# A change to a kernel

A Trainium2 kernel in raw Bass. Each change is traced through the code before it is run; then its result is given, and at the end why.

## The inputs

From the reference program:

~~~python
D_MODEL = 1024
BATCH = 1
SEQ = 1024
DEPTH = 1
CONV_W = D_MODEL // 2
N_HEADS = 8
HEAD_DIM = (D_MODEL - CONV_W) // N_HEADS
ATTN_W = N_HEADS * HEAD_DIM
IN_COLS = 3 * CONV_W + 3 * ATTN_W
CONV_K = 3
D_FF = 2816
PLE_DIM = 256
DILATED_PAIRS = ((128, 1), (512, 4), (2048, 16))
BLOCK = 128
EPS = 1e-6
CHUNK = 64
Q_BLOCK = 128
HEAD_DIM_2 = 64
MIX_WIDTH = D_MODEL
A_WIDTH = MIX_WIDTH // 2
B_WIDTH = MIX_WIDTH - A_WIDTH
A_HEADS = A_WIDTH // HEAD_DIM_2
B_HEADS = B_WIDTH // HEAD_DIM_2
KV_LATENT = 128
IDX_HEADS = 4
IDX_DIM = 32
TOPK_MAX = 256
NUM_BUCKETS = 32
MAX_DISTANCE = 128
ROPE_BASE = 10000.0
RMS_EPS = 1e-6
GN_EPS = 1e-5
FFN_HIDDEN = ((-(-(8 * D_MODEL) // 3) + 255) // 256) * 256
IN_SIZES = [A_WIDTH, KV_LATENT, IDX_HEADS * IDX_DIM, IDX_DIM, IDX_HEADS,
            B_WIDTH, B_WIDTH, B_WIDTH, B_WIDTH]
IN_WIDTH = sum(IN_SIZES)
IN_OFFSETS = [int(o) for o in np.cumsum(IN_SIZES)[:-1]]
_drawn_inputs = setup_inputs
def setup_inputs(seed=0):
    out = dict(first_inputs(seed))
    for name, value in second_inputs(seed + 1).items():
        if name != "x":
            out[name + "_2"] = value
    return out
def setup_inputs(seed=0):
    import zlib
    import numpy as np
    out = dict(_drawn_inputs(seed))
    spreads = {}
    factors = {'conv_b': 8.0,
     'ffn_conv_b': 8.0,
     'g_ple': 7.038,
     'norm1_w_2': 4.484,
     'q_norm_w_2': 8.0,
     'k_norm_w_2': 8.0,
     'kv_norm_w_2': 8.0,
     'rel_bias_2': 8.0,
     'ret_gn_w_2': 8.0,
     'ret_gn_b_2': 8.0,
     'norm2_w_2': 5.919}
    for name, (base, spread) in spreads.items():
        noise = np.random.default_rng([zlib.crc32(name.encode()), seed]).standard_normal(out[name].shape)
        drawn = base * np.exp(spread * noise) if base else spread * noise
        out[name] = __import__('jax').numpy.asarray(drawn.astype(out[name].dtype))
    for name, factor in factors.items():
        out[name] = (out[name] * factor).astype(out[name].dtype)
    return out
~~~

## The kernel

This version passes the check below. Parts that the changes do not touch are left out, as marked.

~~~python
from contextlib import ExitStack
import concourse.bass as bass
from concourse import mybir
ALU = mybir.AluOpType
ACT = mybir.ActivationFunctionType
F32 = mybir.dt.float32
F32R = mybir.dt.float32r
I32 = mybir.dt.int32
NEG = -1.0e30
T = 1024
NH = 8
GROUPS = [(0, 5), (5, 10), (10, 14), (14, 18), (18, 22)]
# ... lines 13 to 24 left out
MATS = [("ident", 128), ("perm", 128), ("adm", 128), ("sel", 128), ("col1", 5)]
# ... lines 26 to 31 left out
class Prog:
    def __init__(self, nc, sems):
        self.sems = sems
        self.eng = {"V": nc.vector, "A": nc.scalar, "T": nc.tensor, "G": nc.gpsimd, "S": nc.sync}
# ... lines 36 to 38 left out
    def wait(self, e, *toks):
        for t in toks:
            if t is None:
                continue
            if isinstance(t, list):
                self.wait(e, *t)
                continue
            s, v = t
            if self.seen[e].get(s, 0) < v:
                self.seen[e][s] = v
                self.eng[e].wait_ge(self.sems[s], v)
    def do(self, e, fn, *toks):
        self.wait(e, *toks)
        self.n[e] += 1
        fn(self.eng[e]).then_inc(self.sems[e], 1)
        return (e, self.n[e])
    def mm(self, fn, *toks):
        self.wait("T", *toks)
        self.last = fn(self.eng["T"])
    def mark(self):
        if self.last is not None:
            self.n["T"] += 1
            self.last.then_inc(self.sems["T"], 1)
            self.last = None
        return ("T", self.n["T"])
    def dma(self, e, s, fn, *toks):
        self.wait(e, *toks)
        self.n[s] += 16
        fn(self.eng[e]).then_inc(self.sems[s], 16)
        return (s, self.n[s])
class Ring:
    def __init__(self, n):
        self.n, self.clock, self.free, self.since = n, n, [[] for _ in range(n)], list(range(n))
    def take(self, k=1):
        at = [i for i in range(0, self.n, k) if all(self.free[j] is not None for j in range(i, i + k))]
        assert at, "buffers still held"
        i = min(at, key=lambda i: max(self.since[i:i + k]))
        w = []
        for j in range(i, i + k):
            w += self.free[j]
            self.free[j] = None
        return i, w
    def give(self, i, *toks, k=1):
        for j in range(i, i + k):
            assert self.free[j] is None
            self.free[j] = list(toks)
            self.since[j] = self.clock
            self.clock += 1
def build(nc, d):
    ctx = ExitStack()
    used = set()
    def sbt(stack, name, shape, dt=F32):
        assert name not in used
        used.add(name)
        return stack.enter_context(nc.sbuf_tensor(name, shape, dt))
    DS = ["w0", "w1", "w2", "cst", "col", "x0", "x1", "x2", "x3", "x4", "x5", "x6", "x7", "y0", "y1", "y2", "y3", "y4", "y5", "y6", "y7", "z0", "z1", "t0", "t1", "sp", "rb", "rl", "out"]
    sems = {s: ctx.enter_context(nc.semaphore("s_" + s)) for s in list("VATG") + DS}
    P = Prog(nc, sems)
    PS = ctx.enter_context(nc.psum_tensor("PS", [128, 4096], F32))
    PB = Ring(8)
    def ps(b, n=512):
        return PS[:, 512 * b:512 * b + n]
    Hh = sbt(ctx, "Hh", [128, 8, T], F32R)
    Hl = sbt(ctx, "Hl", [128, 8, T], F32R)
    Wr = sbt(ctx, "Wr", [128, 3, 1024])
# ... lines 104 to 106 left out
    rr = sbt(ctx, "rr", [128, T])
    K1 = sbt(ctx, "K1", [128, 4, 512])
    cols = sbt(ctx, "cols", [128, NCOL])
    mats = sbt(ctx, "mats", [128, NMAT])
    sml = sbt(ctx, "sml", [128, 512])
    K1R = Ring(4)
    def col(name, j=0):
        return cols[:, COL[name] + j:COL[name] + j + 1]
# ... lines 115 to 118 left out
    ident = mat("ident")
    gq1, gq2 = sml[:, 100:101], sml[:, 101:102]
    ident = mat("ident")
    gq1, gq2 = sml[:, 100:101], sml[:, 101:102]
# ... lines 123 to 144 left out
    def load_unit():
# ... lines 146 to 153 left out
        raw_t[u] = P.dma("S", f"w{s}", lambda e: e.dma_start(Wr[:, s, 0:w], ap), raw_free.get(u - 3))
    def conv_unit():
# ... lines 156 to 161 left out
        a = P.do("A", lambda e: e.activation(Wh[:, s, 0:w], Wr[:, s, 0:w], ACT.Copy), raw_t[u], w_free.get(u - 3))
# ... lines 163 to 166 left out
    def use_unit():
        u = ws["use"]
        ws["use"] += 1
        while ws["conv"] <= min(u + 1, len(units) - 1) and (ws["conv"] < 3 or ws["conv"] - 3 in w_free):
            conv_unit()
            load_unit()
        assert ws["conv"] > u
        return u, u % 3, cv_t[u]
# ... lines 175 to 181 stand in the diff
    def run_later(n):
# ... lines 183 to 193 stand in the diff
    def tk_of(xt, k, half):
        if not isinstance(xt, dict):
            return xt
        return xt[k, half] if (k, half) in xt else xt[k]
    def dense(nk, xh, xl, xt, consumer, halves=(0, 1), ticks=True):
        u, s, wt = use_unit()
        for half in halves:
            pend = len(later)
            b, bw = PB.take()
            for k in range(nk):
                xk = tk_of(xt, k, half)
                for n, (wa, xa) in enumerate(((Wl, xh), (Wh, xl), (Wh, xh))):
                    P.mm(lambda e, b=b, wa=wa, xa=xa, k=k, half=half, n=n: e.matmul(
                        ps(b), wa[:, s, 128 * k:128 * k + 128], xa(k, half),
                        start=(k == 0 and n == 0), stop=(k == nk - 1 and n == 2)), wt, bw, xk)
                if ticks and k % 3 == 2:
                    tick()
            tok = P.mark()
            run_later(pend)
            consumer(half, b, tok)
            if ticks:
                tick()
        done_unit(u, tok)
    def hk(t):
        return lambda k, half: t[:, k, 512 * half:512 * half + 512]
    Hhk, Hlk = hk(Hh), hk(Hl)
    def dense_tok(xt, consumer):
        flush()
        banks = [PB.take() for _ in range(8)]
        for kg in range(4):
            u, s, wt = use_unit()
            for i in range(8):
# ... lines 226 to 232 left out
                if kg == 3:
                    consumer(i, b, P.mark())
            done_unit(u, P.mark())
    class Sum:
        def __init__(self, eng="G"):
            self.t, self.first, self.eng = None, True, eng
        def add(self, x, sl, tok, fast=False):
            key = (sl.start, sl.stop)
            if key not in self.done:
                self.done[key] = P.do("A", lambda e: e.activation(acc[:, sl], x, ACT.Square), tok, self.prev)
# ... lines 243 to 245 left out
            a = P.do("A", lambda e: e.activation(K1[:, i, 0:n], x, ACT.Square), tok, w)
            g = P.do("V" if fast else self.eng, lambda e: e.tensor_tensor(acc[:, sl], acc[:, sl], K1[:, i, 0:n], ALU.add),
# ... lines 248 to 257 left out
    def rnorm(j, toks):
# ... lines 259 to 262 left out
        t = P.mark()
        acc_free["t"] = t
        a = P.do("A", lambda e: e.activation(sml[:, 104:112], ps(b, 8), ACT.Sqrt, bias=col("eps6")), t, t_cols,
                 rn_free["t"])
        PB.give(b, a)
        v = P.do("V", lambda e: e.reciprocal(sml[:, 112:120], sml[:, 104:112]), a, rn_free["t"])
# ... lines 269 to 277 left out
    def split(dh, dl, src, tok, w, eng="V"):
# ... lines 279 to 281 left out
    def norm_to_h(X, gname, rn, xtok, hw, tiles=range(8), give=True):
        b, rt = rn
        out = {}
        for half in range(2):
            sl = slice(512 * half, 512 * half + 512)
            for k in tiles:
                i, w = K1R.take()
                v = P.do("V", lambda e, k=k, i=i, half=half, sl=sl: e.scalar_tensor_tensor(
                    out=K1[:, i, :], in0=X(k)[:, sl], scalar=col(gname, k), in1=ps(b + half), op0=ALU.mult, op1=ALU.mult),
                    rt, xtok(k, half), w)
                a, l = split(Hh[:, k, sl], Hl[:, k, sl], K1[:, i, :], v, hw, eng="V" if k % 3 == 0 else "G")
# ... lines 293 to 297 left out
    hn = Ring(3)
    def headnorm(half, b, tok, out, gcol, one=False):
        i, w = K1R.take()
        sq = K1[:, i, :]
        nh, cj = (1, 3) if one else (2, 1)
        a0 = P.do("A", lambda e: e.activation(out, ps(b), ACT.Copy), tok)
        a = P.do("A", lambda e: e.activation(sq, ps(b), ACT.Square), tok, w)
        PB.give(b, a)
        res = {}
        def second():
            z, zw = hn.take()
            s0 = 128 + 16 * z
            b2, bw = PB.take()
            for t4 in range(4):
                P.mm(lambda e, t4=t4: e.matmul(PS[:, 512 * b2 + nh * t4:512 * b2 + nh * t4 + nh],
                                               sq[:, 128 * t4:128 * t4 + 128], mat("col1", cj, nh),
                                               start=True, stop=True), bw, a, t_cst)
            t = P.mark()
            a2 = P.do("A", lambda e: e.activation(sml[:, s0:s0 + 4 * nh], ps(b2, 4 * nh), ACT.Sqrt, bias=col("eps6")),
                      t, t_cols, zw)
            PB.give(b2, a2)
            v = P.do("V", lambda e: e.reciprocal(sml[:, s0 + 8:s0 + 8 + 4 * nh], sml[:, s0:s0 + 4 * nh]), a2, zw)
            def third():
                r = sml[:, s0 + 8:s0 + 8 + 4 * nh].rearrange("p (h n) -> p h n", n=1)
                a3 = P.do("A", lambda e: e.activation(sq.rearrange("p (h n) -> p h n", h=4 * nh),
                                                      r.to_broadcast([128, 4 * nh, 128 // nh]), ACT.Copy), v, t)
                hn.give(z, a3)
                def fourth():
                    b3, bw = PB.take()
                    for t4 in range(4):
                        P.mm(lambda e, t4=t4: e.transpose(PS[:, 512 * b3 + 128 * t4:512 * b3 + 128 * t4 + 128],
                                                          sq[:, 128 * t4:128 * t4 + 128], ident), bw, a3)
                    t = P.mark()
                    K1R.give(i, t)
                    v2 = P.do("V", lambda e: e.scalar_tensor_tensor(out=out, in0=out, scalar=gcol, in1=ps(b3),
                                                                    op0=ALU.mult, op1=ALU.mult), t, a0)
                    PB.give(b3, v2)
                    res["t"] = v2
                later.append(fourth)
            later.append(third)
        later.append(second)
        return res
    stX = ExitStack()
    X = sbt(stX, "X1", [128, 8, T])
    xt = {}
    for half in range(2):
        sl = slice(512 * half, 512 * half + 512)
        for k in range(8):
            n = 8 * half + k
            xt[k, half] = P.dma("S", f"x{k}" if half == 0 else f"y{k}",
                                lambda e, k=k, sl=sl: e.dma_start(X[:, k, sl], d["xT"][k][:, sl]))
    t_cols = P.dma("S", "col", lambda e: e.dma_start(cols[:, :], d["cols"]))
    t_cst = P.dma("S", "cst", lambda e: e.dma_start(mats[:, :], d["mats"]))
    t_gq = P.do("V", lambda e: e.tensor_scalar(gq1, col("q_norm_g"), 0.125, None, ALU.mult), t_cols)
    t_gq = P.do("V", lambda e: e.tensor_scalar(gq2, col("q_norm_w_2"), 0.125, None, ALU.mult), t_cols)
    for _ in range(3):
        load_unit()
    sm = new_sum("V")
    for half in range(2):
        sl = slice(512 * half, 512 * half + 512)
        for k in range(8):
            sm.add(X[:, k, sl], sl, xt[k, half])
    ht = norm_to_h(lambda k: X[:, k, :], "g_mix", rnorm(0, list(sm.done.values())), lambda k, half: xt[k, half], None)
    x_dead = [ht[7, 1], ht[6, 1]]
    stX.close()
    stM = ExitStack()
# ... lines 364 to 374 stand in the diff
    qk_t = []
    for e in "VAGT":
        P.wait(e, x_dead)
    for n in range(8):
        dst, g = (KT, col("k_norm_g")) if n < 4 else (QT, gq1)
        def cons(half, b, tok, dst=dst, g=g, n=n):
            qk_t.append(headnorm(half, b, tok, dst[:, n % 4, 512 * half:512 * half + 512], g))
        dense(8, Hhk, Hlk, ht, cons)
    flush()
    v_t = []
    def cons_v(i, b, tok):
        a = P.do("A", lambda e: e.activation(Vt[:, i, :], ps(b), ACT.Copy), tok)
        PB.give(b, a)
        v_t.append(a)
# ... lines 389 to 395 stand in the diff
            if pre:
                pre(s)
            h, i = steps[s]
            W = 128 * (i + 1)
            nb = 1 if W <= 512 else 2
            b, bw = PB.take(nb)
# ... lines 402 to 405 left out
            t = P.mark()
            p, pw = pp.take()
            bap, bt, brel = bias(h, i, W)
            v = P.do("V", lambda e: e.tensor_tensor_reduce(
                out=PPb[:, p, 0:W], in0=PS[:, 512 * b:512 * b + W], in1=bap, scale=-1.0, scalar=3.0e38,
                op0=ALU.add, op1=ALU.min, accum_out=mnb[:, s % 64:s % 64 + 1]), t, bt, pw)
            PB.give(b, v, k=nb)
            brel(v)
            a = P.do("A", lambda e: e.activation(PPb[:, p, 0:W], PPb[:, p, 0:W], ACT.Exp, bias=mnb[:, s % 64:s % 64 + 1],
                                                 scale=-1.0, accum_out=sxb[:, s % 64:s % 64 + 1]), v)
            q[s] = (W, nb, p, a)
        def stage1(s):
            W, nb, p, a = q[s]
            h, i = steps[s]
            b, bw = PB.take(nb)
            for c in range(i + 1):
                P.mm(lambda e, c=c: e.transpose(PS[:, 512 * b + 128 * c:512 * b + 128 * c + 128],
                                                PPb[:, p, 128 * c:128 * c + 128], ident), bw, a, t_cst)
            t = P.mark()
            pp.give(p, t)
            r = P.do("V", lambda e: e.reciprocal(rxb[:, s % 64:s % 64 + 1], sxb[:, s % 64:s % 64 + 1]), a)
            k, kw = pt.take()
            tt = []
            for c in range(nb):
                w = min(512, W - 512 * c)
                src = ps(b + c, w)
                dst = PTb[:, k, 512 * c:512 * c + w]
                if c == 0:
                    tt.append(P.do("A", lambda e, dst=dst, src=src: e.activation(dst, src, ACT.Copy), t, kw))
                else:
                    tt.append(P.do("V", lambda e, dst=dst, src=src: e.tensor_copy(dst, src), t, kw))
            PB.give(b, *tt, k=nb)
            q[s] = (k, tt, r)
        def stage2(s):
            h, i = steps[s]
            k, tt, r = q.pop(s)
            b, bw = PB.take()
            for c in range(i + 1):
                va, vt = vv(h, c)
                P.mm(lambda e, c=c, va=va: e.matmul(ps(b, 64), PTb[:, k, 128 * c:128 * c + 128], va,
                                                    start=(c == 0), stop=(c == i)), bw, tt, vt)
            t = P.mark()
            pt.give(k, t)
            oap, ow = out(h, i)
            v = P.do("V", lambda e: e.tensor_scalar(oap, ps(b, 64), rxb[:, s % 64:s % 64 + 1], None, ALU.mult), t, r, ow)
            PB.give(b, v)
# ... lines 452 to 464 stand in the diff
        if h < 8:
            tb[h] = P.dma("S", "t0", lambda e: e.dma_start(rr[:, :], d["T1"][h]), tb["free"])
    load_tb(0)
    steps = [(h, i) for h in range(8) for i in range(8)]
    def qk1(h, i, c, w):
        r = slice(64 * (h % 2), 64 * (h % 2) + 64)
        return QT[r, h // 2, 128 * i:128 * i + 128], KT[r, h // 2, c:c + w], [x["t"] for x in qk_t]
    def bias1(h, i, W):
# ... lines 473 to 476 left out
        return rr[:, T - W:T], tb[h], rel
# ... lines 478 to 481 left out
    def ya(h):
        return YX[:, :] if h < 2 else QT[:, h // 2 - 1, :]
    def out1(h, i):
        return ya(h).rearrange("p (i n) -> p i n", i=8)[:, i, 64 * (h % 2):64 * (h % 2) + 64], [P.mark()]
    bg.append(attention(steps, (PP, PT, mn, sx, rx), qk1, bias1,
# ... lines 487 to 514 stand in the diff
            v = P.do("V", lambda e: e.tensor_tensor(YC[:, z, sl], ps(b), YC[:, z, sl], ALU.mult), tok, st["y"])
            PB.give(b, v)
            a = smc.add(YC[:, z, sl], sl, v)
            if half:
                t = P.dma("S", f"z{z}", lambda e: e.dma_start(d["yscr"][j], YC[:, z, :]), v)
                st["yc"][z] = [t, a]
                yc_t.append(t)
        dense(8, Hhk, Hlk, ht, cons_c)
        dense(8, Hhk, Hlk, ht, cons_x)
        dense(8, Hhk, Hlk, ht, cons_b)
    win_done = P.mark()
    rn = rnorm(4, list(smc.done.values()))
    yh_c = {}
    for pair in (0, 2):
        for j in (pair, pair + 1):
            z = j % 2
            yh_c["t", j] = P.dma("S", f"z{z}", lambda e, j=j, z=z: e.dma_start(YC[:, z, :], d["yscr"][j]),
                                 yc_t, st["yc"][z])
        part = norm_to_h(lambda k: YC[:, k % 2, :], "g_out_conv", rn, lambda k, half: yh_c["t", k], win_done,
                         (pair, pair + 1), give=(pair == 2))
        st["yc"] = [[part[pair, 0], part[pair, 1]], [part[pair + 1, 0], part[pair + 1, 1]]]
# ... lines 536 to 539 left out
    for i in range(8):
        for q4 in range(4):
            k, w = K1R.take()
            src = ya(2 * q4).rearrange("p (i n) -> p i n", i=8)[:, i, :]
            a = P.do("A", lambda e, i=i, k=k, q4=q4, src=src: e.activation(
                K1[:, k, 0:128], src, ACT.Square, accum_out=sml[:, 4 * i + q4:4 * i + q4 + 1]), yall, w)
            K1R.give(k, a)
    v = P.do("V", lambda e: e.tensor_reduce(sml[:, 80:88], sml[:, 0:32].rearrange("p (i n) -> p i n", i=8),
                                            mybir.AxisListType.X, ALU.add), a)
    a = P.do("A", lambda e: e.activation(sml[:, 88:96], sml[:, 80:88], ACT.Sqrt, bias=col("eps6"), scale=1.0 / 512), v, t_cols)
    v = P.do("V", lambda e: e.reciprocal(sml[:, 80:88], sml[:, 88:96]), a)
    def tok_to_h(srcs, i, j0, w, scale, gain, eng="V", hw=None):
        b, bw = PB.take()
        for c in range(4):
            P.mm(lambda e, c=c: e.transpose(PS[:, 512 * b + 128 * c:512 * b + 128 * c + 128], srcs[c], ident),
                 bw, w, t_cst)
        t = P.mark()
        pv = ps(b).rearrange("p (c n) -> p c n", c=4)
        k, kw = K1R.take()
        tmp = K1[:, k, 0:512].rearrange("p (c n) -> p c n", c=4)
        if gain is not None:
            v = P.do("V", lambda e: e.tensor_tensor(tmp, pv, gain, ALU.mult), t, kw)
        else:
            v = P.do("V", lambda e: e.tensor_copy(tmp, pv), t, kw)
# ... lines 564 to 570 left out
    for i in range(8):
        srcs = [ya(2 * q4).rearrange("p (i n) -> p i n", i=8)[:, i, :] for q4 in range(4)]
        for q4 in range(4):
            src = srcs[q4]
            if q4 % 2:
                v2 = P.do("V", lambda e, i=i, src=src: e.tensor_scalar(src, src, sml[:, 80 + i:81 + i], None, ALU.mult), v0)
            else:
                a2 = P.do("A", lambda e, i=i, src=src: e.activation(src, src, ACT.Copy, scale=sml[:, 80 + i:81 + i]), v0)
        t, a3, l3 = tok_to_h(srcs, i, 4, [v2, a2], None, ga, hw=win_done, eng="G" if i % 2 else "V")
# ... lines 580 to 582 left out
        for half in range(2):
            yh[j, half] = yat[half]
    rr_free["t"] = tb["free"]
    stM.close()
    mix_dead = [t, a3, yat[1], yat[0]] + list(yh_c.values())
    def out_proj(name, src, srct, yh, dead):
        st = ExitStack()
        X = sbt(st, name, [128, 8, T])
# ... lines 591 to 593 left out
        for m in range(8):
            def cons(half, b, tok, m=m):
                sl = slice(512 * half, 512 * half + 512)
                v = P.do("V", lambda e: e.tensor_tensor(X[:, m, sl], ps(b), X[:, m, sl], ALU.add), tok, xt[m])
                PB.give(b, v)
                sm.add(X[:, m, sl], sl, v, m >= 6)
                xo[m, half] = v
            dense(8, Hhk, Hlk, yh, cons)
        return st, X, sm, xo, P.mark()
    def ffn(X, gname, xo, sm, hdone, conv, last):
        ht = norm_to_h(lambda k: X[:, k, :], gname, rnorm(0, list(sm.done.values())), lambda k, half: xo[k, half], hdone)
        st = ExitStack()
# ... lines 606 to 621 left out
                        a = P.do("A", lambda e: e.activation(GB[:, z, 2 + 512 * half:514 + 512 * half], ps(b), ACT.Copy),
                                 tok, gbf[z], zp)
                        PB.give(b, a)
                        if half:
                            v = P.do("V", lambda e: e.tensor_scalar(SG[:, :], GB[:, z, 2:T + 2], col("ffn_conv_w", 44 + f),
                                                                    col("ffn_conv_b", f), ALU.mult, ALU.add), a, s["sg"])
                            v = P.do("V", lambda e: e.scalar_tensor_tensor(
                                out=SG[:, :], in0=GB[:, z, 1:T + 1], scalar=col("ffn_conv_w", 22 + f), in1=SG[:, :],
                                op0=ALU.mult, op1=ALU.add), v)
                            v = P.do("V", lambda e: e.scalar_tensor_tensor(
                                out=SG[:, :], in0=GB[:, z, 0:T], scalar=col("ffn_conv_w", f), in1=SG[:, :],
                                op0=ALU.mult, op1=ALU.add), v)
# ... lines 634 to 636 left out
                        a = P.do("A", lambda e: e.activation(GB[:, z, 2 + 512 * half:514 + 512 * half], ps(b), ACT.Silu),
                                 tok, gbf[z], zp)
# ... lines 639 to 643 left out
                    v = P.do("V", lambda e: e.tensor_tensor(gs, ps(b), gs, ALU.mult), tok, s["silu"])
# ... lines 645 to 653 left out
                    v = P.do("V", lambda e: e.tensor_tensor(X[:, m, sl], ps(b), X[:, m, sl], ALU.add), tok,
                             xo[m, half], nxo.get((m, half)))
# ... lines 656 to 671 left out
    ht = norm_to_h(lambda k: X[:, k, :], "g_ple", rnorm(0, list(sm.done.values())), lambda k, half: xo[k, half], hd)
# ... lines 673 to 686 left out
        def cons_g(half, b, tok, z=z):
            a = P.do("A", lambda e: e.activation(SGP[:, z, 512 * half:512 * half + 512], ps(b), ACT.Sigmoid), tok, sgf[z])
            PB.give(b, a)
            s["a"] = a
        def cons_p(half, b, tok, z=z, m=m):
            sl = slice(512 * half, 512 * half + 512)
            v = P.do("V", lambda e: e.tensor_tensor(SGP[:, z, sl], ps(b), SGP[:, z, sl], ALU.mult), tok, s["a"])
            PB.give(b, v)
            v = P.do("V", lambda e: e.tensor_tensor(X[:, m, sl], SGP[:, z, sl], X[:, m, sl], ALU.add), v, xo[m, half])
# ... lines 696 to 704 left out
    ht = norm_to_h(lambda k: X[:, k, :], "norm1_w_2", rnorm(0, list(nsm.done.values())), lambda k, half: nxo[k, half], hd)
    stX.close()
    dead = [ht[7, 1], ht[6, 1]] + spt
    for e in "VAGT":
        P.wait(e, dead)
# ... lines 710 to 720 left out
    rb = sbt(stI, "rb", [32, 8 + 384])
    RR = sbt(stI, "RR", [128, 8, 384])
    ct = {}
# ... lines 724 to 727 left out
        P.mm(lambda e, b=b, h=h: e.matmul(ps(b, 384), rb[:, h:h + 1].to_broadcast([32, 128]), rb[:, 8:392],
                                          start=True, stop=True), bw, trb)
        t = P.mark()
        a = P.do("A", lambda e, b=b, h=h: e.activation(RR[:, h, :], ps(b, 384), ACT.Copy), t)
# ... lines 732 to 734 left out
    def copy_cons(dst, fn=None, eng="A", tag=None):
        def cons(half, b, tok):
            sl = slice(512 * half, 512 * half + 512)
            if eng == "A":
                v = P.do("A", lambda e: e.activation(dst[:, sl], ps(b), fn or ACT.Copy), tok, ct.get(tag + "f"))
            else:
                v = P.do("V", lambda e: e.tensor_copy(dst[:, sl], ps(b)), tok, ct.get(tag + "f"))
            PB.give(b, v)
            ct.setdefault(tag, [])
            ct[tag] = [v] if half == 0 else ct[tag] + [v]
# ... lines 745 to 748 left out
    for half in range(2):
        b, bw = PB.take()
        P.mm(lambda e, b=b, half=half: e.matmul(ps(b), mat("sel"), IWT[:, 512 * half:512 * half + 512],
                                                start=True, stop=True), bw, ct["iw"], t_cst)
        t = P.mark()
        a = P.do("A", lambda e, b=b, half=half: e.activation(IK[:, 512 * half:512 * half + 512], ps(b), ACT.Copy), t)
# ... lines 755 to 758 left out
        P.mm(lambda e, i=i: e.transpose(PS[:, 512 * b + 128 * i:512 * b + 128 * i + 128],
                                        IWT[:, 128 * i:128 * i + 128], ident), bw, ct["iw"])
    t = P.mark()
    iwv = PS[:, 512 * b:512 * b + 1024].rearrange("p (i n) -> p i n", i=8)[:, :, 32:36]
    t_iw = P.do("V", lambda e: e.tensor_scalar(IW[:, :, :], iwv, 0.5, None, ALU.mult), t)
# ... lines 764 to 769 left out
    ct["sc"] = {}
    ixr = Ring(2)
    IX = sbt(stI, "IX", [128, 2, T])
    def index_scores(i):
# ... lines 774 to 776 left out
        for h in range(4):
            b, bw = PB.take(nb)
            r = slice(32 * h, 32 * h + 32)
            for c in range(nb):
                w = min(512, W - 512 * c)
                P.mm(lambda e, c=c, w=w, r=r: e.matmul(ps(b + c, w), IQ[r, 128 * i:128 * i + 128],
                                                       IK[r, 512 * c:512 * c + w], start=True, stop=True),
                     bw, ct["iq"], ct["ik"])
            t = P.mark()
            k, kw = ixr.take()
            a = P.do("A", lambda e, k=k, b=b: e.activation(IX[:, k, 0:W], PS[:, 512 * b:512 * b + W], ACT.Relu,
                                                           scale=32.0 ** -0.5), t, kw)
            PB.give(b, a, k=nb)
            if h == 0:
                v = P.do("V", lambda e, k=k: e.tensor_scalar(sc, IX[:, k, 0:W], IW[:, i, 0:1], None, ALU.mult), a, t_iw)
            else:
                v = P.do("V", lambda e, k=k, h=h: e.scalar_tensor_tensor(
                    out=sc, in0=IX[:, k, 0:W], scalar=IW[:, i, h:h + 1], in1=sc, op0=ALU.mult, op1=ALU.add), a, v)
            ixr.give(k, v)
            yield
        d_ = sc[:, W - 128:W]
        v = P.do("V", lambda e: e.scalar_tensor_tensor(out=d_, in0=mat("adm"), scalar=1.0e8, in1=d_, op0=ALU.mult,
                                                       op1=ALU.add), v, t_cst)
        ct["sc"][i] = v
    cu = sml[:, 32:38].bitcast(I32)
    xm = sml[:, 38:44].bitcast(I32)
    cand = sml[:, 44:50]
    cnt = sml[:, 50:56]
    kb_ = sml[:, 56:62].bitcast(I32)
    thr = sml[:, 64:70]
    def topk():
        junk = acc[:, :].bitcast(mybir.dt.bfloat16)
        jt = [None, None]
        v = P.do("V", lambda e: e.memset(cu, 0))
        v = P.do("V", lambda e: e.memset(xm, -1), v)
        for bit in range(31, -1, -1):
            imm = (1 << bit) - (1 << 32 if bit == 31 else 0)
            if bit == 31:
                v = P.do("V", lambda e: e.memset(cand.bitcast(I32), 0), v)
            else:
                v = P.do("V", lambda e, imm=imm: e.tensor_scalar(cand.bitcast(I32), cu, imm, None, ALU.bitwise_or), v)
                v = P.do("V", lambda e: e.tensor_tensor(cand.bitcast(I32), cand.bitcast(I32), xm, ALU.bitwise_xor), v)
            for i in range(2, 8):
                W = 128 * (i + 1)
                c = P.do("V", lambda e, i=i, W=W: e.tensor_scalar(
                    junk[:, T * (i % 2):T * (i % 2) + W], SC[:, SOFF[i]:SOFF[i] + W], cand[:, i - 2:i - 1], None, ALU.is_ge, ALU.add,
                    accum_out=cnt[:, i - 2:i - 1]), v, ct["sc"][i], jt[i % 2])
                jt[i % 2] = c
                yield
            if bit == 31:
                v = P.do("V", lambda e: e.tensor_scalar(kb_, cnt, 255.5, -2147483648.0, ALU.is_ge, ALU.mult), c)
                v = P.do("V", lambda e: e.tensor_copy(cu, kb_), v)
                w_ = P.do("V", lambda e: e.tensor_scalar(cnt, cnt, 255.5, None, ALU.is_ge), v)
                w_ = P.do("V", lambda e: e.tensor_scalar(xm, cnt, -2147483647.0 - 1.0, None, ALU.mult), w_)
                w2 = P.do("V", lambda e: e.tensor_scalar(kb_, cnt, 1.0, None, ALU.subtract), w_)
                v = P.do("V", lambda e: e.tensor_tensor(xm, xm, kb_, ALU.bitwise_or), w2)
            else:
                v = P.do("V", lambda e, bit=bit: e.tensor_scalar(kb_, cnt, 255.5, float(1 << bit), ALU.is_ge, ALU.mult), c)
                v = P.do("V", lambda e: e.tensor_tensor(cu, cu, kb_, ALU.bitwise_or), v)
# ... lines 836 to 843 stand in the diff
    def cons_c(half, b, tok):
        cn.append(headnorm(half, b, tok, CT[:, 512 * half:512 * half + 512], col("kv_norm_w_2"), one=True))
    dense(8, Hhk, Hlk, ht, cons_c)
    flush()
    kn = []
    for half in range(2):
        b, bw = PB.take()
        P.mm(lambda e, b=b, half=half: e.matmul(ps(b), wkv[:, 0:128], CT[:, 512 * half:512 * half + 512],
                                                start=True, stop=True), bw, [x["t"] for x in cn], tkv)
        t = P.mark()
        flush()
        kn.append(headnorm(half, b, t, KA[:, 512 * half:512 * half + 512], col("k_norm_w_2")))
        flush()
    b, bw = PB.take()
    for i in range(8):
        P.mm(lambda e, i=i: e.matmul(PS[:, 512 * b + 64 * i:512 * b + 64 * i + 64], CT[:, 128 * i:128 * i + 128],
                                     wkv[:, 128:192], start=True, stop=True), bw)
    t = P.mark()
    t_va = P.do("A", lambda e: e.activation(VA[:, :, :], ps(b).rearrange("p (i n) -> p i n", i=8), ACT.Copy), t)
    PB.give(b, t_va)
    flush()
    drain()
    idead = [t_va, t] + [x["t"] for x in kn + cn] + [v for v in ct["sc"].values()] + [t_iw, t_scr]
# ... lines 867 to 872 left out
    KR = sbt(stR, "KR", [128, 2, T])
    GG = sbt(stR, "GG", [128, 2, T])
    RW = rr
# ... lines 876 to 880 left out
    bst = sbt(stR, "bst", [128, 16, 6])
    bag = sbt(stR, "bag", [128, 16, 2])
    rsd = sbt(stR, "rsd", [128, 16])
    for e in "VAGT":
        P.wait(e, idead)
    t_cs = P.dma("S", "sp", lambda e: e.dma_start(CS[:, :, :], d["cs"]), idead)
# ... lines 887 to 905 stand in the diff
            sl = slice(512 * half, 512 * half + 512)
            b, bw = PB.take()
            P.mm(lambda e, b=b, sl=sl: e.matmul(ps(b), mat("perm"), RW[:, sl], start=True, stop=True), bw, ct["rw"])
            t = P.mark()
            g = P.do("G", lambda e, sl=sl: e.tensor_tensor(dst[:, sl], RW[:, sl], CS[:, 0, sl], ALU.mult),
                     ct["rw"], t_cs, free)
            k, kw = K1R.take()
            v = P.do("V", lambda e, b=b, sl=sl, k=k: e.tensor_tensor(K1[:, k, 0:512], ps(b), CS[:, 1, sl], ALU.mult),
                     t, kw, t_cs)
            PB.give(b, v)
            g2 = P.do("G", lambda e, sl=sl, k=k: e.tensor_tensor(dst[:, sl], dst[:, sl], K1[:, k, 0:512], ALU.add), v, g)
            K1R.give(k, g2)
            out.append(g2)
        ct["rwf"] = [t, g]
        return out
    k2r = Ring(2)
    def retention(j, y, qr, kr, vbt, ggt):
        QRy, KRy, VBy, GGy = QR[:, y, :], KR[:, y, :], VB[:, y, :, :], GG[:, y, :]
        for c in range(8):
# ... lines 925 to 927 left out
            for h in range(2):
                r = slice(64 * h, 64 * h + 64)
                P.mm(lambda e, b=b, h=h, r=r, sl=sl: e.matmul(ps(b + h, 128), KRy[r, sl], QRy[r, sl], start=True,
                                                              stop=True), bw, kr, qr)
            t = P.mark()
            sdv = SD[:, z, :].rearrange("p (h n) -> p h n", h=2)
            v_sd = P.do("V", lambda e, b=b, sdv=sdv: e.tensor_tensor(
                sdv, PS[:, 512 * b:512 * b + 1024].rearrange("p (h n) -> p h n", h=2)[:, :, 0:128],
                DQ[:, 256 * j:256 * j + 256].rearrange("p (h n) -> p h n", h=2), ALU.mult), t, ct.get(("sdf", z)), t_dq)
            PB.give(b, v_sd, k=2)
            b, bw = PB.take()
            P.mm(lambda e, b=b, sl=sl: e.transpose(ps(b, 128), KRy[:, sl], ident), bw)
            t = P.mark()
            for h in range(2):
                a_kd = P.do("A", lambda e, b=b, h=h, z=z: e.activation(
                    KD[:, z, 64 * h:64 * h + 64], ps(b, 128)[:, 64 * h:64 * h + 64], ACT.Copy,
                    scale=col("kdec", 2 * j + h)), t, ct.get(("kdf", z)))
            PB.give(b, a_kd)
            yield
            b, bw = PB.take(2)
            for h in range(2):
                r = slice(64 * h, 64 * h + 64)
                o = slice(512 * (b + h), 512 * (b + h) + 64)
                P.mm(lambda e, z=z, h=h, o=o, c=c: e.matmul(
                    PS[:, o], SD[:, z, 128 * h:128 * h + 128], VBy[:, c, 64 * h:64 * h + 64],
                    start=True, stop=(c == 0)), bw, v_sd, vbt)
                if c:
                    P.mm(lambda e, z=z, h=h, o=o, r=r, sl=sl: e.matmul(
                        PS[:, o], QRy[r, sl], ST[r, z, :], start=False, stop=True), ct["st"])
            t_y = P.mark()
            ct["sdf", z] = t_y
            yv = PS[:, 512 * b:512 * b + 1024].rearrange("p (h n) -> p h n", h=2)[:, :, 0:64]
            a_y = P.do("A", lambda e, c=c, yv=yv: e.activation(YT[:, c, :].rearrange("p (h n) -> p h n", h=2), yv,
                                                               ACT.Copy), t_y, rel_t["yt"])
            PB.give(b, a_y, k=2)
            if c < 7:
# ... lines 964 to 966 left out
                t = P.mark()
                ct["kdf", z] = t
                sv = []
                for h in range(2):
                    r = slice(64 * h, 64 * h + 64)
                    o = slice(512 * b + 64 * h, 512 * b + 64 * h + 64)
                    if c == 0:
                        sv.append(P.do("V", lambda e, r=r, o=o, z=z: e.tensor_copy(ST[r, 1 - z, :], PS[r, o]), t, t_y))
                    else:
                        sv.append(P.do("V", lambda e, r=r, o=o, z=z: e.scalar_tensor_tensor(
                            out=ST[r, 1 - z, :], in0=ST[r, z, :], scalar=cols[r, COL["g128"] + j:COL["g128"] + j + 1],
                            in1=PS[r, o], op0=ALU.mult, op1=ALU.add), t, t_y, ct["st"]))
                PB.give(b, *sv)
                ct["st"] = sv
# ... lines 981 to 983 left out
            yield
        rel_t["r", y] = t_y
        vg = P.do("V", lambda e: e.tensor_copy(rsd[:, :], bag[:, :, 1]), v_bag)
        a = P.do("A", lambda e: e.activation(rsd[:, :], rsd[:, :], ACT.Sqrt, bias=col("eps5")), vg)
# ... lines 988 to 990 left out
                v2 = P.do("V", lambda e, c=c, h=h: e.tensor_scalar(
                    YT[:, c, 64 * h:64 * h + 64], YT[:, c, 64 * h:64 * h + 64], bag[:, 2 * c + h, 0:1],
                    rsd[:, 2 * c + h:2 * c + h + 1], ALU.subtract, ALU.mult), v, a_y)
        yield
        b, bw = PB.take(2)
        for c in range(8):
            P.mm(lambda e, b=b, c=c: e.transpose(PS[:, 512 * b + 128 * c:512 * b + 128 * c + 128], YT[:, c, :], ident),
                 bw, v2)
        t = P.mark()
        rel_t["yt"] = t
        for half in range(2):
            sl = slice(512 * half, 512 * half + 512)
            k, kw = k2r.take()
            a = P.do("A", lambda e, b=b, half=half, k=k: e.activation(
                K2[:, k, :], ps(b + half), ACT.Identity, bias=col("ret_gn_b_2", j), scale=col("ret_gn_w_2", j)), t, kw)
# ... lines 1006 to 1009 left out
        t = P.dma("S", f"y{j}", lambda e: e.dma_start(d["yscr"][j], GGy), v)
        ob_t.append(t)
        rel_t["gg", y] = t
        yield
    for j in range(4):
        y = j % 2
        dense(8, Hhk, Hlk, ht, copy_cons(RW[:, :], tag="rw"))
        qr = rotary(QR[:, y, :], rel_t["r", y])
        qdv = DQ[:, 1024 + 128 * j:1024 + 128 * j + 128].rearrange("p (a n) -> p a n", a=1).to_broadcast([128, 8, 128])
        q8 = QR[:, y, :].rearrange("p (a n) -> p a n", a=8)
        qd = P.do("G", lambda e, qdv=qdv, q8=q8: e.tensor_tensor(q8, q8, qdv, ALU.mult), qr, t_dq)
        dense(8, Hhk, Hlk, ht, copy_cons(RW[:, :], tag="rw"))
        kr = rotary(KR[:, y, :], rel_t["r", y])
        dense(8, Hhk, Hlk, ht, copy_cons(RW[:, :], tag="rw"))
        b, bw = PB.take(2)
        for c in range(8):
            P.mm(lambda e, b=b, c=c: e.transpose(PS[:, 512 * b + 128 * c:512 * b + 128 * c + 128],
                                                 RW[:, 128 * c:128 * c + 128], ident), bw, ct["rw"])
        t = P.mark()
        ct["rwf"] = [t]
        vbt = []
        for half in range(2):
            vbt.append(P.do("A", lambda e, b=b, half=half, y=y: e.activation(
                VB[:, y, 4 * half:4 * half + 4, :], ps(b + half).rearrange("p (c n) -> p c n", c=4), ACT.Copy),
                t, rel_t["r", y]))
        PB.give(b, vbt[1], k=2)
# ... lines 1036 to 1076 stand in the diff
    sx2 = sbt(stA, "sx2", [128, 64])
    rx2 = sbt(stA, "rx2", [128, 64])
    one = sbt(stA, "one", [128, T])
    for e in "VAGT":
        P.wait(e, rdead)
    t_one = P.do("V", lambda e: e.memset(one[:, :], 1.0))
    need = sml[:, 72:80]
    mt = {}
    mm_free = [None, None]
    def mask(i):
# ... lines 1087 to 1096 left out
        v1 = P.do("V", lambda e: e.tensor_scalar(eq, sc, th, None, ALU.is_equal), ct["thr"])
# ... lines 1098 to 1108 left out
    def pre2(s):
# ... lines 1110 to 1119 left out
        ct["s"] = s
    def bias2(h, i, W):
# ... lines 1122 to 1124 left out
        return MM[:, z, 0:W], bt[ct["s"]], rel
    def qk2(h, i, c, w):
        r = slice(64 * (h % 2), 64 * (h % 2) + 64)
        return QA[r, h // 2, 128 * i:128 * i + 128], KA[r, c:c + w], [x["t"] for x in qa_t + kn]
# ... lines 1129 to 1131 left out
    def post2(s, v):
        h, i = steps2[s]
        ya_t.append(v)
        if h == 7:
            t, a, l = tok_to_h([YA2[:, i % 2, 128 * c:128 * c + 128] for c in range(4)], i, 0, ya_t[-8:], None, None,
                               hw=win_done, eng="G")
            ya_f[i % 2] = t
            yat[i // 4] += [a, l]
    def load_b():
        for j in range(4):
            for half in range(2):
                sl = slice(512 * half, 512 * half + 512)
                k, kw = K1R.take()
                t = P.dma("S", f"x{k}", lambda e: e.dma_start(K1[:, k, :], d["yscr"][j][:, sl]), ob_t[j], kw)
                a, l = split(Hh[:, 4 + j, sl], Hl[:, 4 + j, sl], K1[:, k, :], t, win_done, eng="G")
                K1R.give(k, a, l)
                yh[4 + j, half] = [a, l]
    load_b()
    bg.append(attention(steps2, (PP2, PT2, mn2, sx2, rx2), qk2, bias2,
              lambda h, c: (VA[:, c, :], t_va),
              lambda h, i: (YA2[:, i % 2, 64 * h:64 * h + 64], ya_f[i % 2]), pre=pre2, post=post2))
    drain()
    for j in range(4):
# ... lines 1155 to 1157 left out
    stA.close()
    stN.close()
    dead = [yat[1], P.mark(), ya_t[-1], yh[7, 1], bt[63]]
    stX, X, sm, xo, hd = out_proj("X3", d["spill"], spt, yh, dead)
    outs = []
    def last(m, half, v, nsm):
        if half:
            outs.append(P.dma("S", "out", lambda e: e.dma_start(d["out"][m], X[:, m, :]), v))
    sm, xo, hd = ffn(X, "norm2_w_2", xo, sm, hd, False, last)
    P.wait("S", outs[-1])
# ... lines 1168 to 1170 left out
def _consts(np):
# ... lines 1172 to 1177 left out
    m["ident"] = np.eye(128, dtype=f)
# ... lines 1179 to 1192 left out
    qd = np.zeros((128, 4, 128), np.float64)
    for j in range(4):
        for half in range(2):
            qd[64 * half:64 * half + 64, j, :] = np.exp((p + 1.0) * lg[2 * j + half])[None, :]
    m["qdec"] = qd.reshape(128, 512).astype(f)
    mats = np.concatenate([m[n] for n, _ in MATS], axis=1)
# ... lines 1199 to 1219 left out
def kernel(**inputs):
# ... lines 1221 to 1231 left out
    w1, w2 = x["w_in"][0], x["w_in_2"][0]
# ... lines 1233 to 1235 left out
    a["wqk1"] = fm(np.concatenate([w1[:, 2048:2560], w1[:, 1536:2048]], axis=1))
    a["wv1"] = tm(w1[:, 2560:3072])
    wb, wc, wx = w1[:, 0:512], w1[:, 512:1024], w1[:, 1024:1536]
# ... lines 1239 to 1244 left out
    qa, ckv, iq, ik, iw, qb, kb, vb, gb = (w2[:, o[n]:o[n + 1]] for n in range(9))
# ... lines 1246 to 1255 left out
    a["rb"] = np.concatenate([x["rel_bias_2"], oh], axis=1)
    a["T1"], a["cs"], a["mats"], a["dq"] = T1, cs, mats, dq
    def pp(v):
        return v.reshape(-1, 128).T
    c = {n: pp(x[n][0]) for n in ("g_mix", "g_ffn", "g_ple", "norm1_w_2", "norm2_w_2", "g_out_conv", "g_out_attn",
                                  "kv_norm_w_2", "ret_gn_w_2", "ret_gn_b_2")}
    c["conv_w"], c["conv_b"] = pp(x["conv_w"][0].reshape(-1)), pp(x["conv_b"][0])
    c["ffn_conv_w"], c["ffn_conv_b"] = pp(x["ffn_conv_w"][0].reshape(-1)), pp(x["ffn_conv_b"][0])
# ... lines 1264 to 1267 left out
    a["cols"] = np.concatenate([c[n] for n, _ in COLS], axis=1)
    nc = _bacc.Bacc("TRN2", target_bir_lowering=False, num_devices=1)
    arrays, d = {}, {}
    for n, v in a.items():
        v = np.ascontiguousarray(v)
        assert v.dtype == f, n
        arrays["in_" + n] = v
        d[n] = nc.dram_tensor("in_" + n, v.shape, F32, kind="ExternalInput").ap()
# ... lines 1276 to 1281 stand in the diff
    return np.ascontiguousarray(r.results[0]["out_0"].reshape(1024, 1024).T)[None]
~~~

## The check

Each version is built for the chip and then run in the instruction-level simulator with its race detector on. The run must end, and the outputs must be finite and agree with the reference within bounds. A version can fail by a data race, a semaphore race, a deadlock, NaN or inf, wrong values, a read of memory that it has not written, or a refusal by the build. The simulator fills memory that was never written with NaN and refuses most reads of bytes that still belong to an earlier tile. The race detector takes semaphore waits and drains, with what follows from them, as order. Queue order serves between TensorE's matmuls and transposes, except in the row-tile case below; on another engine it does not order a compute instruction's write after an earlier compute instruction's read, whatever the distance. It also counts as data races, when nothing orders them, two engines on one PSUM bank and 32-partition quadrant, reads included; two matmuls from different row tiles of one tiling mode into one bank and quadrant; and two Pool instructions in which different Q7 cores both read or both write the same 16 partitions, the cores being counted from each operand's start partition. A wait on an engine's compute instruction covers its earlier compute instructions. Most reads of SBUF or PSUM bytes last written under another tensor's name are refused, padding included.

## Change 1, to the kernel above

~~~diff
--- before.py
+++ after.py
@@ -175,7 +175,7 @@
     def done_unit(u, tok):
         w_free[u] = tok
     later = []
-    bg = []
+    bg, bg2 = [], []
     def flush():
         while later:
             later.pop(0)()
@@ -183,11 +183,13 @@
         for _ in range(n):
             later.pop(0)()
     def tick():
-        if bg:
-            try:
-                next(bg[0])
-            except StopIteration:
-                bg.pop(0)
+        for q, n in ((bg, 1), (bg2, 2)):
+            for _ in range(n):
+                if q:
+                    try:
+                        next(q[0])
+                    except StopIteration:
+                        q.pop(0)
     def drain():
         while bg:
             tick()
@@ -364,11 +366,11 @@
     QT = sbt(stM, "QT", [128, 4, T])
     KT = sbt(stM, "KT", [128, 4, T])
     Vt = sbt(stM, "Vt", [128, 8, 512])
-    PP = sbt(stM, "PP", [128, 2, T])
+    PP = sbt(stM, "PP", [128, 3, T])
     PT = sbt(stM, "PT", [128, 2, T])
     YX = sbt(stM, "YX", [128, T])
     YC = sbt(stM, "YC", [128, 2, T])
-    ZC = sbt(stM, "ZC", [128, 2, T + 2])
+    ZC = sbt(stM, "ZC", [128, 1, T + 2])
     mn = sbt(stM, "mn", [128, 64])
     sx = sbt(stM, "sx", [128, 64])
     rx = sbt(stM, "rx", [128, 64])
@@ -389,7 +391,7 @@
     dense_tok(ht, cons_v)
     def attention(steps, names, qk, bias, vv, out, pre=None, post=None):
         PPb, PTb, mnb, sxb, rxb = names
-        pp = Ring(2)
+        pp = Ring(3)
         pt = Ring(2)
         q = {}
         def stage0(s):
@@ -452,13 +454,13 @@
             if post:
                 post(s, v)
         n = len(steps)
-        for s in range(n + 2):
+        for s in range(n + 3):
             if s < n:
                 stage0(s)
-            if 1 <= s <= n:
-                stage1(s - 1)
-            if s >= 2:
-                stage2(s - 2)
+            if 2 <= s <= n + 1:
+                stage1(s - 2)
+            if s >= 3:
+                stage2(s - 3)
             yield
     tb = {"free": None}
     def load_tb(h):
@@ -487,28 +489,28 @@
                         lambda h, c: (Vt[:, c, 64 * h:64 * h + 64], v_t), out1, post=post1))
     zpad = P.do("V", lambda e: e.memset(ZC[:, :, 0:2], 0.0))
     smc = new_sum("G", acc_free["t"])
-    st = {"zc": [None, None], "yc": [None, None]}
+    st = {"zc": [None], "yc": [None, None]}
     yc_t = []
     for j in range(4):
         z = j % 2
         def cons_c(half, b, tok, z=z, j=j):
-            a = P.do("A", lambda e: e.activation(ZC[:, z, 2 + 512 * half:514 + 512 * half], ps(b), ACT.Copy), tok,
-                     st["zc"][z])
+            a = P.do("A", lambda e: e.activation(ZC[:, 0, 2 + 512 * half:514 + 512 * half], ps(b), ACT.Copy), tok,
+                     st["zc"][0])
             PB.give(b, a)
             st["ca", half] = a
         def cons_x(half, b, tok, z=z, j=j):
-            zs = ZC[:, z, 2 + 512 * half:514 + 512 * half]
+            zs = ZC[:, 0, 2 + 512 * half:514 + 512 * half]
             v = P.do("V", lambda e: e.tensor_tensor(zs, ps(b), zs, ALU.mult), tok, st["ca", half], zpad)
             PB.give(b, v)
             if half:
                 y = YC[:, z, :]
-                v = P.do("V", lambda e: e.tensor_scalar(y, ZC[:, z, 2:T + 2], col("conv_w", 8 + j), col("conv_b", j),
+                v = P.do("V", lambda e: e.tensor_scalar(y, ZC[:, 0, 2:T + 2], col("conv_w", 8 + j), col("conv_b", j),
                                                         ALU.mult, ALU.add), v, st["yc"][z])
-                v = P.do("V", lambda e: e.scalar_tensor_tensor(out=y, in0=ZC[:, z, 1:T + 1], scalar=col("conv_w", 4 + j),
+                v = P.do("V", lambda e: e.scalar_tensor_tensor(out=y, in0=ZC[:, 0, 1:T + 1], scalar=col("conv_w", 4 + j),
                                                                in1=y, op0=ALU.mult, op1=ALU.add), v)
-                v = P.do("V", lambda e: e.scalar_tensor_tensor(out=y, in0=ZC[:, z, 0:T], scalar=col("conv_w", j),
+                v = P.do("V", lambda e: e.scalar_tensor_tensor(out=y, in0=ZC[:, 0, 0:T], scalar=col("conv_w", j),
                                                                in1=y, op0=ALU.mult, op1=ALU.add), v)
-                st["zc"][z] = v
+                st["zc"][0] = v
                 st["y"] = v
         def cons_b(half, b, tok, z=z, j=j):
             sl = slice(512 * half, 512 * half + 512)
@@ -836,8 +838,6 @@
             yield
         v = P.do("V", lambda e: e.tensor_tensor(thr.bitcast(I32), cu, xm, ALU.bitwise_xor), v)
         ct["thr"] = v
-        while True:
-            yield
     for i in range(2, 8):
         bg.append(index_scores(i))
     cn = []
@@ -887,19 +887,10 @@
     t_dq = P.dma("S", "rl", lambda e: e.dma_start(DQ[:, :], d["dq"]), idead, rr_free["t"], acc_free["t"])
     P.wait("A", rr_free["t"])
     P.wait("V", acc_free["t"])
-    topk_steps = topk()
+    bg2.append(topk())
     rel_t = {z: None for z in ((n, y) for n in ("r", "gg") for y in range(2))}
     rel_t["yt"] = None
     ob_t = []
-    def both(gen):
-        while True:
-            for _ in range(2):
-                next(topk_steps)
-            try:
-                next(gen)
-            except StopIteration:
-                return
-            yield
     def rotary(dst, free):
         out = []
         for half in range(2):
@@ -1036,41 +1027,53 @@
         ct["ggf"] = rel_t["gg", y]
         dense(8, Hhk, Hlk, ht, copy_cons(GG[:, y, :], fn=ACT.Silu, tag="gg"))
         drain()
-        bg.append(both(retention(j, y, [qd], kr, vbt, ct["gg"])))
+        bg.append(retention(j, y, [qd], kr, vbt, ct["gg"]))
+    qa_t, qs_t = [], []
+    stage = [GG[:, 0, :], rr[:, :]]
+    sfree = [rel_t["gg", 0], ct["rwf"]]
+    for j in range(4):
+        z = j % 2
+        P.wait("A", sfree[z])
+        P.wait("V", sfree[z])
+        mine = []
+        def cons(half, b, tok, z=z, mine=mine):
+            mine.append(headnorm(half, b, tok, stage[z][:, 512 * half:512 * half + 512], gq2))
+        dense(8, Hhk, Hlk, ht, cons)
+        def put(j=j, z=z, mine=mine):
+            later.append(lambda: later.append(lambda: later.append(go)))
+            def go():
+                sfree[z] = P.dma("S", f"x{j}", lambda e: e.dma_start(d["qscr"][j], stage[z]), [x["t"] for x in mine])
+                qs_t.append(sfree[z])
+        put()
+        flush() if j == 3 else None
+        if j < 3:
+            run_later(0)
+        while j == 1 and len(qs_t) < 1 or j == 2 and len(qs_t) < 2:
+            run_later(1)
+    flush()
+    win_done = P.mark()
     drain()
-    ret_dead = [P.mark(), vbt, ob_t, qd, kr] + [P.do("V", lambda e: e.memset(sml[:, 98:99], 0.0)),
-                                                 P.do("A", lambda e: e.activation(sml[:, 99:100], ident[:, 0:1], ACT.Copy))]
+    ret_dead = [P.mark(), vbt, ob_t, qd, kr, qs_t] + [P.do("V", lambda e: e.memset(sml[:, 98:99], 0.0)),
+                                                      P.do("A", lambda e: e.activation(sml[:, 99:100], ident[:, 0:1], ACT.Copy))]
     stR.close()
     QA = sbt(stN, "QA", [128, 4, T])
     BN = sbt(stN, "BN", [128, 8, 256])
     for e in "VAGT":
         P.wait(e, ret_dead)
+    for j in range(4):
+        qa_t.append({"t": P.dma("S", f"x{j}", lambda e, j=j: e.dma_start(QA[:, j, :], d["qscr"][j]), ret_dead)})
     r0 = d["rscr"]
     rsrc = bass.AP(tensor=r0.tensor, offset=127, ap=[[8 * 384 - 1, 128], [384, 8], [1, 256]])
     t_bn = P.dma("S", "rb", lambda e: e.dma_start(BN[:, :, :], rsrc), t_scr, ret_dead)
-    def rest():
-        for _ in range(240):
-            next(topk_steps)
-            next(topk_steps)
-            yield
-    bg.append(rest())
-    qa_t = []
-    for j in range(4):
-        def cons(half, b, tok, j=j):
-            qa_t.append(headnorm(half, b, tok, QA[:, j, 512 * half:512 * half + 512], gq2))
-        dense(8, Hhk, Hlk, ht, cons)
-    flush()
-    win_done = P.mark()
-    bg.clear()
-    for _ in range(240):
-        next(topk_steps)
+    while bg2:
+        tick()
     yh = {}
     rdead = [win_done] + [x["t"] for x in qa_t]
     stA = ExitStack()
     MM = sbt(stA, "MM", [128, 2, T])
     MN = sbt(stA, "MN", [128, 2, 256])
     SE = [acc, rr]
-    PP2 = sbt(stA, "PP2", [128, 2, T])
+    PP2 = sbt(stA, "PP2", [128, 3, T])
     PT2 = sbt(stA, "PT2", [128, 2, T])
     YA2 = sbt(stA, "YA2", [128, 2, 512])
     mn2 = sbt(stA, "mn2", [128, 64])
@@ -1276,6 +1279,7 @@
     d["out"] = nc.dram_tensor("out_0", (8, 128, 1024), F32, kind="ExternalOutput").ap()
     d["spill"] = nc.dram_tensor("spill", (8, 128, 1024), F32, kind="Internal").ap()
     d["rscr"] = nc.dram_tensor("rscr", (128, 8, 384), F32, kind="Internal").ap()
+    d["qscr"] = nc.dram_tensor("qscr", (4, 128, 1024), F32, kind="Internal").ap()
     d["yscr"] = nc.dram_tensor("yscr", (4, 128, 1024), F32, kind="Internal").ap()
     build(nc, d)
     r = _run(nc, [arrays], core_ids=[0])
~~~

### Trace

1. The diff in order.
- `bg2` and `tick`: one step of `bg[0]` and up to two of `bg2[0]` per tick.
- `PP`, `PP2` grow from 2 to 3 slots of 4 KiB, and `pp = Ring(3)`. `ZC` shrinks from 2 to 1 slot.
- `attention`: stage1 trails by 2 steps, stage2 by 3, over `n + 3` trips.
- Conv: `ZC` index 0 and `st["zc"]` with one entry.
- `topk`: the endless tail is gone. `both` and `rest` are gone, and `bg2.append(topk())` replaces them.
- Second-layer Q: headnorm into `stage = [GG[:, 0, :], rr[:, :]]`, DMA to `qscr` on semaphores `x0`..`x3`, then DMA into `QA` on the same `x0`..`x3`.
- `ret_dead` gains `qs_t`. A new DRAM tensor `qscr` is (4,128,1024).

2. Attention skew. Trip 0: stage0(0). Trip 2: stage0(2), stage1(0). Trip 3: stage0(3), stage1(1), stage2(0). Trip 66: stage2(63). `pp` holds slots for s, s-1 and s-2 when stage0(s) has run, and stage1(s-2) gives one back. Three slots suffice. `q[s]` is set, replaced and popped in order. Banks are taken and given within each stage. The columns `s % 64` do not wrap for 64 steps.

3. Does the later stage2 overwrite a live `QT`? For h=2, `out1` writes `QT[:, 0, :]`. Its readers are heads 0 and 1 in stage0, issued many steps before. `[P.mark()]` makes the writer wait for TensorE's newest mark, which covers them. This closes.

4. Conv with one `ZC`. At j=1 `cons_c` waits `st["zc"][0]`, the last VectorE reader of j=0. `cons_x` waits `st["ca", half]`. The pad columns 0:2 are written once by `zpad` and never overwritten. Nothing is lost by sharing the slot.

5. Space. In stM, +4096 bytes (`PP`) against -4104 (`ZC`). In stA, `PP2` adds 4 KiB. The total cannot be formed exactly, since `NCOL`, `SC` and some allocations are left out. A rough sum is 116 KiB of large permanent buffers, nearly 5 KiB of small ones, about 46 KiB for stN and about 39 KiB for stA, which is near 206 KiB. The Trainium skill's SBUF page gives about 208 KiB usable, so this is tight but not shown to exceed.

6. Topk. `bg2` starts after VectorE waited `idead` and `acc_free["t"]`. It writes `acc` as junk, plus `sml` 32:70, and runs on VectorE with explicit tokens. `while bg2: tick()` runs it to its end, so `ct["thr"]` is set before `mask` needs it. The printed retention lines do not touch `acc`. The pop on StopIteration inside the two-step loop is guarded by `if q`.

7. Staging, first trips. `retention(3)` is still in `bg` and uses y=1, so `GG[:, 0, :]` is out of use once `rel_t["gg", 0]` (the DMA of retention 2) arrives. `rr` was last read by the transposes marked in `ct["rwf"] = [t]`. The earlier GpSimd reads were waited for by ScalarE when it wrote the third `RW`. `P.wait("A", ...)` and `P.wait("V", ...)` cover both headnorm writers.

8. Does `go` run after both `res["t"]` exist? After j=0: later = [third0, second1, L1]. In j=1 half 0: [fourth0, third1, L2], plus second0'. In half 1: [fourth1, go, third0'], plus second1'. Then L1' is added. The while at j=1 runs fourth1, then go, so `mine` has both tokens and `sfree[0]` is the DMA token before j=2 reuses stage 0. At j=2 the same happens for stage 1. At j=3 flush pops fourth1, go, then third0, second1, L1, and so on to fourth1 and the last go. `K1R` has three slots held at most. This closes.

9. DRAM order. QA loads wait `ret_dead`, which holds `qs_t`, so each `qscr` write has landed. On `x{j}` the sync engine has waited for the store's full count before issuing the load, so those two increments do not mix. `rr` and `GG` are released by the same list.

10. Do the QA increments stay apart from the next use of `x0`..`x3`? QA: `P.dma("S", f"x{j}", ... QA[:, j, :] ..., ret_dead)`, giving ("x_j", v_j). The waiters are `for e in "VAGT": P.wait(e, rdead)`, where `rdead` contains `[x["t"] for x in qa_t]`. The sync engine is not in "VAGT".

11. Next, `load_b()` issues `P.dma("S", f"x{k}", lambda e: e.dma_start(K1[:, k, :], ...), ob_t[j], kw)`. `ob_t[j]` was already waited for through `ret_dead`. For the first four takes, `kw` is what last freed the K1 slots: after the Q headnorms this is `K1R.give(i, t)` with a TensorE mark made before the flush ended. All those marks precede the QA loads, since `ret_dead` holds a later `P.mark()`. The `t_bn` DMA between them waits only `t_scr, ret_dead`. Topk's VectorE steps add nothing to the sync queue. Thus no printed line makes the sync engine wait for ("x_j", v_j).

12. Numbers: let x0 stand at B after the `qscr` store. The QA load takes it to B+16, and V, A, G and T wait for B+16. The load_b DMA on x0 takes it to B+32 and can be issued while the QA load is in flight. The DMA page of the Trainium skill says that engines finish independently, that completion is not FIFO per issuing engine, and that two DMAs sharing one semaphore can satisfy a wait before the first has landed. The wait at B+16 can be met by a mixture of both DMAs' increments.

13. Does a consumer stand between? load_b's split needs ("x_k", B+32) on its engines, after their `rdead` wait, but the DMA issue itself precedes that. The second four takes have `kw = [a, l]`, which follow `rdead`; the first four do not. In the old version `qa_t` held VectorE tokens and no QA DMA used `x*`, so this overlap is new. The `out` DMAs differ, since their only printed wait is for the grand total. Lines 1129 to 1131 are unseen.

14. Weighing: scheduling, staging and conv close. The space sum is tight. The fault is the reuse of `x0`..`x3` by `load_b` while QA loads on them may be pending and four engines wait on the lower value. It stands in the program structure on every schedule, so the forecast is a semaphore race reported around the QA load and `load_b`.

Verdict before the run: it fails with a semaphore race (chance of passing: 10 in 100).

### Result

The version failed with a semaphore race.

~~~text
SemaphoreRace: Pool (I-14746) waits for semaphore $109 s_x0 >= 80, which can be met by SP (I-14730) (incremented it to 80) and also by SP (I-14764) (incremented it to 96): on hardware the wait may pass after either.
~~~

## Trying a fix

Steps 10 to 13 found it. Pool's `s_x0 >= 80` is the `rdead` wait; I-14730, to 80, is the `QA` load and I-14764, to 96, is `load_b`. SP needs the `QA` counts before `load_b`, for `x0` to `x3` alike. Adding SP to the `rdead` loop covers all four.

~~~diff
--- before.py
+++ after.py
@@ -1081,5 +1081,5 @@
     rx2 = sbt(stA, "rx2", [128, 64])
     one = sbt(stA, "one", [128, T])
-    for e in "VAGT":
+    for e in "VAGTS":
         P.wait(e, rdead)
     t_one = P.do("V", lambda e: e.memset(one[:, :], 1.0))
~~~

SP now waits for the full count of each `QA` load before `load_b` raises `x0` to `x3` again. The later increments are then ordered after those that Pool and the other engines counted. The loads wait only for `ret_dead`, issued earlier, so no cycle arises, and no space is added. The remaining risk is a second fault behind this one, in the staging, the three-slot attention or the left-out mask lines, though the traced orders close. Chance of passing: 86 in 100.

The patched version passed the check.

The run confirms the cure in the simulator; the patched version was not run on a chip. SP now issues `load_b` after the counts that the engines await have landed. The patch gives up the overlap of `load_b` with the `QA` loads, whose data `load_b` does not need. Four separate semaphores, one for each `QA` load and none of them raised by `load_b`, would keep the overlap. One semaphore shared by the four loads would not do, since the engines wait for each load's count while the others may be in flight.

## Why change 1 failed

A wait for a DMA's count races with an uncounted increment that is ordered neither after the wait nor after the increments it counted. Before the change, `qa_t` held VectorE tokens, and no `QA` load shared a semaphore with `load_b`.

A chip would be exposed too: the Trainium skill's DMA page says two DMAs in flight on one semaphore can fill a wait before the first has landed. Consumers could then read an unfinished `QA`.

The trace in hindsight. The forecast was right. Steps 10 to 12 decided it: waits on the `QA` loads, no path from those loads to the sync engine, and `load_b` reusing the semaphores. Step 13 rightly excluded the second `load_b` round. The tight space sum of step 5 rested on left-out allocations; the patched version passes with the same buffers, so it fits. That pass also leaves the skew, single `ZC`, `topk` and staging of steps 2 to 8 standing in the simulator.

To carry over. When a compute result becomes a DMA load, look for the next DMA on the same semaphore and check that its issuer waits, directly or through others, for the earlier load's full count or for every waiter on it.
